# A change to a kernel

A Trainium2 kernel in Tile. Each change is traced through the code before it is run; then its result is given, and at the end why.

## The inputs

From the reference program:

~~~python
D_MODEL = 1024
BATCH = 1
SEQ = 512
DEPTH = 2
GRID_W = 64
CTX_LEN = 256
N_MIXERS = 2
N_ATTN_LAYERS = (DEPTH + N_MIXERS - 1) // N_MIXERS
N_RET_LAYERS = DEPTH // N_MIXERS
HEAD_DIM = 64
N_HEADS = D_MODEL // HEAD_DIM
N_KV_HEADS = N_HEADS // 4
GQA_GROUP = N_HEADS // N_KV_HEADS
WINDOW = 128
ATTN_BLOCK = 128
ATTN_PROJ = (N_HEADS + 2 * N_KV_HEADS) * HEAD_DIM
RET_HEADS = D_MODEL // 256
RET_QK_DIM = D_MODEL // RET_HEADS
RET_V_DIM = 2 * D_MODEL // RET_HEADS
RET_VWIDTH = 2 * D_MODEL
RET_CHUNK = 128
RET_PROJ = 2 * D_MODEL + 2 * RET_VWIDTH
D_FF = -(-8 * D_MODEL // (3 * 256)) * 256
ROPE_BASE = 10000.0
EPS = 1e-6
NEG_INF = -1e30
kernel_name = 'hybrid_swa_sink_retention_dit'
_drawn_inputs = setup_inputs
def setup_inputs(seed: int = 0) -> dict:
    key = jax.random.key(seed)
    ks = jax.random.split(key, 19)
    f32 = jnp.float32
    def nrm(k, shape, scale):
        return jax.random.normal(k, shape, f32) * scale
    gamma = 1.0 - 2.0 ** (-5.0 - np.arange(RET_HEADS))
    decay_init = jnp.asarray(np.log(gamma / (1.0 - gamma)), dtype=f32)
    return {
        'x': nrm(ks[0], (BATCH, SEQ, D_MODEL), 1.0),
        'c': nrm(ks[1], (BATCH, D_MODEL), 1.0),
        'ctx': nrm(ks[2], (BATCH, CTX_LEN, D_MODEL), 1.0),
        'c_ctx': nrm(ks[3], (D_MODEL,), 1.0),
        'ada_w': nrm(ks[4], (DEPTH, D_MODEL, 6 * D_MODEL), 0.5 * D_MODEL ** -0.5),
        'ada_b': nrm(ks[5], (DEPTH, 6 * D_MODEL), 0.02),
        'norm1_g': 1.0 + nrm(ks[6], (DEPTH, D_MODEL), 0.02),
        'norm2_g': 1.0 + nrm(ks[7], (DEPTH, D_MODEL), 0.02),
        'ffn_w_in': nrm(ks[8], (DEPTH, D_MODEL, 2 * D_FF), D_MODEL ** -0.5),
        'ffn_w_out': nrm(ks[9], (DEPTH, D_FF, D_MODEL), D_FF ** -0.5),
        'attn_w_qkv': nrm(ks[10], (N_ATTN_LAYERS, D_MODEL, ATTN_PROJ), D_MODEL ** -0.5),
        'attn_q_norm': 1.0 + nrm(ks[11], (N_ATTN_LAYERS, HEAD_DIM), 0.02),
        'attn_k_norm': 1.0 + nrm(ks[12], (N_ATTN_LAYERS, HEAD_DIM), 0.02),
        'attn_sink': nrm(ks[13], (N_ATTN_LAYERS, N_HEADS), 0.5),
        'attn_w_o': nrm(ks[14], (N_ATTN_LAYERS, N_HEADS * HEAD_DIM, D_MODEL), (N_HEADS * HEAD_DIM) ** -0.5),
        'ret_w_qkvg': nrm(ks[15], (N_RET_LAYERS, D_MODEL, RET_PROJ), D_MODEL ** -0.5),
        'ret_decay_logit': decay_init[None, None, :] + nrm(ks[16], (N_RET_LAYERS, 2, RET_HEADS), 0.01),
        'ret_gn_g': 1.0 + nrm(ks[17], (N_RET_LAYERS, RET_VWIDTH), 0.02),
        'ret_w_o': nrm(ks[18], (N_RET_LAYERS, RET_VWIDTH, D_MODEL), RET_VWIDTH ** -0.5),
    }
def setup_inputs(seed=0):
    import zlib
    import numpy as np
    out = dict(_drawn_inputs(seed))
    spreads = {}
    factors = {'norm1_g': 7.681,
     'norm2_g': 6.412,
     'attn_q_norm': 8.0,
     'attn_k_norm': 8.0,
     'attn_sink': 8.0,
     'ret_gn_g': 8.0}
    for name, (base, spread) in spreads.items():
        noise = np.random.default_rng([zlib.crc32(name.encode()), seed]).standard_normal(out[name].shape)
        drawn = base * np.exp(spread * noise) if base else spread * noise
        out[name] = jnp.asarray(drawn.astype(out[name].dtype))
    for name, factor in factors.items():
        out[name] = (out[name] * factor).astype(out[name].dtype)
    return out
~~~

## The kernel

This version passes the check below. Parts that the changes do not touch are left out, as marked.

~~~python
import math
from contextlib import ExitStack
import concourse.bass as bass
import concourse.tile as tile
from concourse import mybir
from concourse._compat import with_exitstack
F32 = mybir.dt.float32
F32R = mybir.dt.float32r
BF16 = mybir.dt.bfloat16
AF = mybir.ActivationFunctionType
ALU = mybir.AluOpType
P = 128
D = 1024
KT = D // P
SX = 512
SC = 256
HD = 64
NH = 16
NKV = 4
DFF = 2816
FT = DFF // P
FFN_GROUPS = (2, 4, 4, 4, 4, 4)
RH = 4
# ... lines 24 to 30 stand in the diff
C_G = C_ADAB + 96
C_QG = C_G + 32
C_KG = C_QG + 1
C_SINK = C_KG + 1
C_DEC = C_SINK + 16
C_GN = C_DEC + 8
C_EPS = C_GN + 16
C_C = C_EPS + 1
N_SMALL = C_C + 16
NM = 7
# ... lines 41 to 43 left out
def dit_kernel(ctx, tc, xT, cT, crow, small, consts, masks, tabs0, tabs1, jtab, adaQ, adaN, adaT, wst, out):
    nc = tc.nc
    mult, add, sub = ALU.mult, ALU.add, ALU.subtract
# ... lines 47 to 50 left out
    cp = ctx.enter_context(tc.tile_pool(name="cp", bufs=1, reuse_waits="tile"))
    rp = ctx.enter_context(tc.tile_pool(name="rp", bufs=1, reuse_waits="tile"))
    psJ = ctx.enter_context(tc.tile_pool(name="psJ", bufs=1, reuse_waits="tile", space=PSUM))
    def T(pool, cols, tag, bufs, dt=F32):
        return pool.tile([P, cols], dt, tag=tag, bufs=bufs, name=tag)
    def pj(n=512):
        return T(psJ, 512, "pj", 2)[:, :n]
    sm_t = cp.tile([P, N_SMALL], F32, name="small_sb")
    cst = cp.tile([P, 256], F32, name="const_sb")
    nc.sync.dma_start(sm_t, small)
    ident, bd = cst[:, 0:128], cst[:, 128:256]
    ones = cp.tile([P, P], F32, name="ones_sb")
    nc.gpsimd.memset(ones, 1.0)
    eps = sm_t[:, C_EPS:C_EPS + 1]
    mods = {(l, s): cp.tile([P, 6, 8], F32, name=f"mod{l}{s}") for l in range(2) for s in range(2)}
# ... lines 66 to 68 left out
    nc.vector.tensor_scalar(gm2, sm_t[:, C_G:C_G + 32], -2.0, None, op0=mult)
    qk_gain = cp.tile([P, 2], F32, name="qk_gain")
    nc.vector.tensor_scalar(qk_gain[:, 0:1], sm_t[:, C_QG:C_QG + 1], -0.25, None, op0=mult)
    nc.vector.tensor_scalar(qk_gain[:, 1:2], sm_t[:, C_KG:C_KG + 1], -2.0, None, op0=mult)
    nsink = cp.tile([P, NH], F32, name="nsink")
    nc.vector.tensor_scalar(nsink, sm_t[:, C_SINK:C_SINK + NH], -1.0, None, op0=mult)
    order = mybir.DependencyInfo(mybir.DependencyClass.NoSync, mybir.DependencyReason.DATA)
    turn = {"pre": None, "lnexp": [], "silu": []}
    def after(ins, others):
        for o in others:
            tc.add_manual_dep(ins.ins, o.ins.name, order, reason="table set turn")
    def ln_exp_turn():
        pre = nc.scalar.preload_act_table_set("natural_log_exp_and_others")
        after(pre, turn["silu"])
        turn.update(pre=pre, lnexp=[], silu=[])
    def lnexp(*args, **kw):
        ins = nc.scalar.activation(*args, **kw)
        after(ins, [turn["pre"]])
        turn["lnexp"].append(ins)
        return ins
    def silu(out_, in_):
        ins = nc.scalar.activation(out_, in_, AF.Silu)
        after(ins, turn["silu"][:1] or turn["lnexp"])
        turn["silu"].append(ins)
    def fold_gain(l, s, which, d0=0, d1=8):
        g0 = (2 * l + which) * 8
        nc.vector.scalar_tensor_tensor(acol[l, s, which][:, d0:d1], mods[l, s][:, 3 * which + 1, d0:d1], 1.0,
# ... lines 96 to 110 left out
    def next_w(pool, own=2, raw=None):
        raw = raw or w_raw()
        hi, lo = w_parts(pool, own)
        nc.scalar.copy(hi, raw)
        nc.vector.tensor_tensor(lo, raw, hi, op=sub)
        return hi, lo
    def mm3(o, w, x, first, last):
# ... lines 118 to 121 left out
        return nc.tensor.matmul(o, whi, xlo, start=False, stop=last)
# ... lines 123 to 125 left out
    def project_pair(ws, hs, os, between=None, at=2):
        for k in range(KT):
            for w, o in zip(ws, os):
                ins = mm3(o, (w[0][:, k * P:(k + 1) * P], w[1][:, k * P:(k + 1) * P]), hs[k], k == 0, k == KT - 1)
            if k == at and between:
                between([ins])
    def split(t, hi, lo):
        nc.scalar.copy(hi, t)
        return nc.vector.tensor_tensor(lo, t, hi, op=sub)
    def load_stream(s):
        res = []
        if s == 0:
            for k in range(KT):
                t = T(rp, 512, "res", 12)
                nc.sync.dma_start(t, xT[:, k, :])
                res.append(t)
        else:
            for k in range(0, KT, 2):
                t = T(rp, 512, "res", 12)
                nc.sync.dma_start(t.rearrange("p (a n) -> p a n", a=2), cT[:, k:k + 2, :])
                res += [t[:, 0:SC], t[:, SC:2 * SC]]
        return res
    def t_sq(n):
        return T(rp, 512, "sq", 2)[:, :n]
# ... lines 150 to 160 left out
    def add_square(s, k, t, c=slice(None), eng=nc.vector, tmp=t_sq, fresh=True):
# ... lines 162 to 166 left out
        ins = nc.scalar.activation(sq, t[:, c], AF.Square)
        eng.tensor_tensor(ssq[s][:, c], ssq[s][:, c], sq, op=add)
        return ins
    def rms(s, c=slice(None), bank=pj, behind=()):
        y = ssq[s][:, c]
        n = y.shape[1]
        tot = bank()[:, :n]
        after(nc.tensor.matmul(tot, ones, y, start=True, stop=True), behind)
        neg_half_rstd(y, t_sq(n), tot, D)
# ... lines 176 to 185 left out
    def modulate(l, s, which, k, res, h, c=slice(None), t=None, behind=()):
# ... lines 187 to 189 left out
        after(nc.vector.scalar_tensor_tensor(t, res[k][:, c], acol[l, s, which][:, k:k + 1], y, mult, mult), behind)
        hi, lo = h[0][:, c], h[1][:, c]
        b = mods[l, s][:, 3 * which, k:k + 1]
        nc.scalar.activation(hi, t, AF.Identity, bias=b)
        return nc.vector.scalar_tensor_tensor(lo, t, b, hi, add, sub)
    def norm_mod(l, s, which, res):
        h = []
        for k in range(KT):
            h.append(h_tiles(s))
            last = modulate(l, s, which, k, res, h[k])
        return h, last
    def gated_add(s, l, part, d, o, res):
        return nc.vector.scalar_tensor_tensor(res[d], o, mods[l, s][:, part, d:d + 1], res[d], mult, add)
    def cond_rows(pool):
        cr = T(pool, 2048, "crow", 1)
        nc.sync.dma_start(cr, crow.broadcast_to([P, 2048]))
        for i in range(2):
            silu(cr[:, i * 1024:(i + 1) * 1024], cr[:, i * 1024:(i + 1) * 1024])
        return cr
    def ada_tile(l, part, d, streams, cr, behind, room, w=None):
        j = part * 8 + d
        if w is None:
            w = T(room, 1024, "adaw", 1 if l else 3)
        (nc.gpsimd if l else nc.sync).dma_start(w, adaT[l, j])
        for s in streams:
            junk = T(rp, 1024, "y0", 1, BF16) if l else T(room, 1024, "junk", 1, BF16)
            after(nc.vector.tensor_tensor_reduce(junk, w, cr[:, s * 1024:(s + 1) * 1024], 1.0,
                                                 sm_t[:, C_ADAB + l * 48 + j:C_ADAB + l * 48 + j + 1], mult, add,
                                                 mods[l, s][:, part, d:d + 1]), behind)
    A = ExitStack()
    psA = A.enter_context(tc.tile_pool(name="psA", bufs=1, reuse_waits="tile", space=PSUM))
    hpool[0] = A.enter_context(tc.tile_pool(name="hA", bufs=1, reuse_waits="tile", side="right"))
    pT = lambda: T(psA, 512, "pT", 2)
    pO = lambda: T(psA, 512, "pO", 1)
    nc.sync.dma_start(cst, consts)
    def cond_columns(pool):
        t = T(pool, 256, "ccol", 1).rearrange("p (k c) -> p k c", c=32)
        nc.vector.memset(t, 0.0)
        silu(t[:, :, 0:2], sm_t[:, C_C:C_C + 16].rearrange("p (k s) -> p k s", s=2))
        return t
    ccol = cond_columns(hpool[0])
    ln_exp_turn()
    def unit_load(u):
        w = []
        for kk in range(4):
            w.append(T(st_p, 1024, "adan", 8))
            nc.sync.dma_start(w[kk], adaN[u, kk])
        return [t[:, a * 512:(a + 1) * 512] for t in w for a in range(2)]
    def ada_unit(u, w, bank=pT, ccol=ccol):
        part, d0 = u // 2, u % 2 * 4
        o = bank()[:, 0:P]
        for k in range(KT):
            for j in range(4):
                nc.tensor.matmul(o[32 * j:32 * j + 32, :], ccol[:, k, :], w[k][:, j * P:(j + 1) * P],
                                 start=k == 0, stop=k == KT - 1)
        rows = t_sq(P)
        nc.scalar.copy(rows, o)
        def finish():
            t = bank()[:, 0:P]
            nc.tensor.transpose(t, rows, ident)
            tv = t.rearrange("p (j c) -> p c j", c=32)
            for s in range(2):
                nc.vector.tensor_tensor(mods[0, s][:, part, d0:d0 + 4], tv[:, s, :],
                                        sm_t[:, C_ADAB + 4 * u:C_ADAB + 4 * u + 4], op=add)
        return finish
# ... lines 255 to 260 left out
    def ada_quarter(q, w, fill):
        o = pT()[:, 0:256]
        for part in range(2):
            for k2 in range(4):
                for j in range(4):
                    k = 2 * k2 + j // 2
                    c0 = (k % 4) * 256 + j % 2 * P
                    nc.tensor.matmul(o[32 * j:32 * j + 32, part * P:(part + 1) * P], ccol[:, k, :],
                                     w[2 * part + k // 4][:, c0:c0 + P], start=k2 == 0, stop=k2 == 3)
        rows = t_sq(256)
        nc.scalar.copy(rows, o)
        fill()
        t = pT()[:, 0:256]
        for part in range(2):
            nc.tensor.transpose(t[:, part * P:(part + 1) * P], rows[:, part * P:(part + 1) * P], ident)
        tv = t.rearrange("p (f h d c) -> p c h f d", f=2, h=2, d=2)
        bias = sm_t[:, C_ADAB:C_ADAB + 16].rearrange("p (f d) -> p f d", f=2)[:, :, 2 * q:2 * q + 2]
        def columns(s):
            col = mods[0, s][:, 0:2, 2 * q:2 * q + 2]
            nc.vector.tensor_tensor(col, tv[:, s, 0], bias, op=add)
            nc.vector.tensor_tensor(col, tv[:, s, 1], col, op=add)
# ... lines 282 to 296 left out
    def split_w(pool):
        wkv.append((T(pool, 1024, "whi", 2, F32R), T(pool, 1024, "wlo", 2, F32R)))
        nc.scalar.copy(wkv[-1][0], raw[len(wkv) - 1])
    def split_low():
        i = lows.pop(0)
# ... lines 302 to 304 left out
    res0 = [load_stream(0), None]
# ... lines 306 to 310 left out
    res0[1] = load_stream(1)
# ... lines 312 to 317 left out
    for i, mt in enumerate(mtmp):
# ... lines 319 to 323 left out
    kvv = [T(ps_v, 512, "kvv", 3) for _ in range(3)]
    def busy(n):
        nc.tensor.matmul(kvv[2][:, :n], ones, res0[0][0][:, :n], start=True, stop=True)
    def squares0(s):
        for k in range(KT):
            add_square(s, k, res0[s][k], tmp=(t_sq, lambda n: T(st_p, SC, "sc", 2)[:, :n])[s])
    def stats0(s):
        squares0(s)
        rms(s, bank=pT)
    def hidden0(s, *ks, between=()):
        y, ts = ssq[s], []
        for k in ks:
# ... lines 336 to 342 left out
            nc.scalar.activation(h[s][k][0], ts[-1], AF.Identity, bias=mods[0, s][:, 0, k:k + 1])
        for b in between:
            b()
        for k, t in zip(ks, ts):
            nc.vector.scalar_tensor_tensor(h[s][k][1], t, mods[0, s][:, 0, k:k + 1], h[s][k][0], add, sub)
    def keys(s, q):
        for j in range(2):
            o = kvx[j] if s == 0 else kvc[:, j * SC:(j + 1) * SC]
            for i, (a, b) in enumerate(((0, 0), (1, 0), (0, 1))):
                for k in (2 * q, 2 * q + 1):
                    last = nc.tensor.matmul(o, wkv[j][a][:, k * P:(k + 1) * P], h[s][k][b],
                                            start=k + i == 0 and (s == 0 or j == 0),
                                            stop=k == KT - 1 and i == 2, skip_group_check=s == 1)
        return last
    def values(s, q, tiles=None):
        first = None
        for t in tiles or ((0, 1, 2, 3), (4, 5))[s]:
            tok = slice((t - 4 * s) * P, (t - 4 * s) * P + P)
            o = kvv[t // 2][:, t % 2 * 256:t % 2 * 256 + 256]
            for k in (2 * q, 2 * q + 1):
                cs = slice((k % 4) * 256, (k % 4) * 256 + 256)
                (whi, wlo), (hi, lo) = wkv[2 + q // 2], h[s][k]
                for i, (a, b) in enumerate(((hi, whi), (hi, wlo), (lo, whi))):
                    ins = nc.tensor.matmul(o, a[:, tok], b[:, cs], start=k + i == 0 and t % 2 == 0,
                                           stop=k == KT - 1 and i == 2, skip_group_check=True)
                    first = first or ins
        return first
    with tc.manual_schedule(engines={mybir.EngineType.PE, mybir.EngineType.DVE, mybir.EngineType.Activation}):
# ... lines 371 to 378 left out
        keys(0, 0)
# ... lines 380 to 386 left out
        rms(1, bank=pT)
        keys(0, 1)
# ... lines 389 to 395 left out
        c1 = ada_quarter(3, wq[3], lambda: keys(1, 0))
# ... lines 397 to 399 left out
        keys(1, 1)
        hidden0(0, 6, 7)
        c1 = ada_unit(UNITS[0], wu[0])
        keys(0, 2)
# ... lines 404 to 409 left out
        for i, mt in enumerate(mtmp):
            nc.vector.tensor_copy(mask[:, 4 * i * P:4 * i * P + mt.shape[1]], mt)
        c1 = ada_unit(UNITS[2], wu[2])
        keys(1, 2)
        c1()
        keys(0, 3)
        last_key = keys(1, 3)
# ... lines 417 to 422 left out
    kn = [T(ap, 1024, "tt", TTB)[:, :512] for _ in range(3)]
    ksq = [T(ap, 656, "pr", PRB)[:, :512] for _ in range(3)]
    off_grid(ap, 16)
    for a, b, o in zip(kn, ksq, (kvx[0], kvc, kvx[1])):
        nc.scalar.activation(b, o, AF.Square)
        nc.scalar.activation(a, o, AF.Identity, scale=qk_gain[:, 1:2])
    def rope_key(t):
        yy = T(ap, 656, "pr", PRB)[:, :512]
# ... lines 431 to 434 left out
    def key_factor(i):
        tot = pT()
        nc.tensor.matmul(tot, bd, ksq[i], start=True, stop=True)
        y = T(ap, 656, "pr", PRB)[:, :512]
        neg_half_rstd(y, ksq[i], tot, HD)
        nc.vector.tensor_tensor(kn[i], kn[i], y, op=mult)
    def key_parts(e, src, tag="k", bufs=8):
        k1, k2 = T(akv, 512, tag, bufs, F32R), T(akv, 512, tag, bufs, F32R)
        src = src[64 * e:64 * e + 64, :]
        nc.scalar.copy(k1[0:64, :], src)
        nc.scalar.copy(k2[64:128, :], src)
# ... lines 446 to 450 left out
    def make_q(j, raw=None):
        w = next_w(ap, 1, raw)
        qs = T(ap, 48, "qs", 4)[:, 0:36].rearrange("p (f n) -> p f n", f=3)
        sqs, o = [], [None, None]
        def part(s, k0, k1):
# ... lines 456 to 459 left out
        def shape(s):
            n = NTOK[s]
            sq, qn = t_sq(n), t_hn(n)
# ... lines 463 to 476 left out
            nc.scalar.copy(qa[0:64, :], qn[0:64, :])
            nc.scalar.copy(qb[64:128, :], qn[64:128, :])
# ... lines 479 to 482 left out
        def norms():
            tot = pj(12)
            for s, sq in enumerate(sqs):
# ... lines 486 to 492 left out
            for e in range(2):
                hd = 2 * j + e
                nc.vector.tensor_scalar(ue[:, e], ue[:, e], nsink[:, hd:hd + 1], -4.0 / HD, op0=mult, op1=mult)
                stats[hd] = qs
        def first():
            part(0, 0, 5)
        def second():
            part(0, 5, KT)
            shape(0)
            part(1, 0, 3)
        def third():
            part(1, 3, KT)
# ... lines 505 to 507 left out
    q0 = make_q(0, q0_raw)
    with tc.manual_schedule(engines={mybir.EngineType.PE}):
        after(values(0, 2), [last_key])
# ... lines 511 to 529 left out
    for t in range(6):
        v = T(akv, 256, "v", 6)
        nc.scalar.copy(v, kvv[t // 2][:, t % 2 * 256:t % 2 * 256 + 256])
        vt.append(v)
    psS.close()
    psA2 = At.enter_context(tc.tile_pool(name="psA2", bufs=1, reuse_waits="tile", space=PSUM))
    pS = lambda n=512: T(psA2, 512, "S2", 3)[:, :n]
# ... lines 537 to 539 left out
    class Block:
        def __init__(self, g, s, b):
            self.g, self.s, self.b = g, s, b
            self.lk = list(range(max(0, b - 1), min(4, b + 2))) if s == 0 else []
            ck = [4, 5]
            self.keys = ck + self.lk if s == 0 and b == 3 else self.lk + ck
            self.pr, self.tt = [], []
        def score(self, i):
            g, s, b, n = self.g, self.s, self.b, len(self.keys) * P
            hd, nl = 4 * g + i, len(self.lk) * P
            if i % 2 == 0:
                self.st = T(ap, 16, "stat", 4)
            st, c = self.st, 2 * (b + 4 * s)
            qt = q[hd, s][:, b * P:(b + 1) * P]
            pt = T(ap, 656, "pr", PRB)[:, :n + 1]
            top = stats[hd][:, 1, c + hd % 2:c + hd % 2 + 1]
            nc.gpsimd.tensor_copy(pt[:, n:n + 1], top)
            lo, x0 = st[:, i % 2:i % 2 + 1], self.lk[0] * P if nl else 0
            if nl == 384:
                runs = [(nl, SC, 5 * P, [(0, SC, kc)]), (0, nl, 2 * P, [(0, nl, kx)])]
            elif nl == 0:
                runs = [(0, SC, 5 * P, [(0, SC, kc)])]
            elif b == 0:
                runs = [(0, n, 3 * P, [(0, nl, kx), (nl, SC, kc)])]
            else:
                runs = [(0, n, 0, [(0, SC, kc), (SC, nl, kx)])]
            for c0, w, m0, parts in runs:
                bank = pS()[:, :w]
# ... lines 568 to 574 stand in the diff
            if i % 2 == 0:
                return
            y = stats[hd][:, 0, c:c + 2]
            nc.vector.scalar_tensor_tensor(st[:, 2:4], st[:, 0:2], -1.0, y, mult, mult)
            for e in range(2):
                pt = self.pr[i - 1 + e]
                lnexp(pt, pt, AF.Exp, scale=y[:, e:e + 1], bias=st[:, 2 + e:3 + e], accum_out=st[:, 4 + e:5 + e])
            nc.vector.reciprocal(st[:, 6:8], st[:, 4:6])
# ... lines 583 to 602 stand in the diff
            if n % 2 and ki == n - 1:
                return t[:, 0:512].rearrange("p (j e q) -> p e j q", j=2, e=2)[:, e]
            return t.rearrange("p (j k e q) -> p k e j q", j=2, k=2, e=2)[:, ki % 2, e]
        def output(self):
            g, s, b = self.g, self.s, self.b
            O = pO()[:, :256]
            for ki, t in enumerate(self.keys):
                vg = vt[t][:, g * HD:(g + 1) * HD]
                f, l = ki == 0, ki == len(self.keys) - 1
                for e in range(2):
                    ins = nc.tensor.matmul(O[64 * e:64 * e + 64, :], vg, self.moving(ki, e), start=f, stop=l)
                    if f:
                        tc.add_manual_dep(ins.ins, self.last.ins.name, run_dep, reason="value products in one run")
            if g == NKV - 1:
                if b == 0:
                    for e in range(2):
                        o_t[s][2 * g + e] = h_tiles(s)
                for e in range(2):
                    hi, lo = o_t[s][2 * g + e]
                    cs = slice(b * P, b * P + P)
                    split(O[:, e * P:e * P + P], hi[:, cs], lo[:, cs])
                return
            if b % 2 == 0:
# ... lines 626 to 641 stand in the diff
            for bp in range(2):
                cs = slice(bp * 256, bp * 256 + 256)
                split(o_raw[g, 0, bp][:, e * 256:e * 256 + 256], hi[:, cs], lo[:, cs])
            o_t[0][2 * g + e] = (hi, lo)
            oc = t_h(1)
            split(o_raw[g, 1, 0][:, e * 256:e * 256 + 256], oc[:, 0:SC], oc[:, SC:])
            o_t[1][2 * g + e] = (oc[:, 0:SC], oc[:, SC:])
    for piece in make_q(1):
        piece()
# ... lines 651 to 654 left out
    dec = sm_t[:, C_DEC:C_DEC + 8]
# ... lines 656 to 667 left out
    for k in range(NTERM - 1, 0, -1):
        nc.vector.scalar_tensor_tensor(t3, t3, 1.0 / (2 * k + 1), t2, add, mult)
    nc.vector.scalar_tensor_tensor(t3, t3, 1.0, t1, add, mult)
    nc.vector.tensor_scalar(t1, dec, 0.0, None, op0=ALU.min)
    nc.vector.scalar_tensor_tensor(lg, t3, -2.0, t1, mult, add)
    dcol = cp.tile([P, 4, RH], F32, name="dcol")
    nc.vector.tensor_scalar(dcol[:, 0, :], lg[:, 0:4], 128.0, None, op0=mult)
    nc.vector.tensor_scalar(dcol[:, 1, :], lg[:, 4:8], 640.0, None, op0=mult)
# ... lines 676 to 694 stand in the diff
        raw, hi, lo = w_raw(), [], []
        for c in range(2):
            hi.append(T(akv, 512, "k", 8, F32R))
# ... lines 698 to 705 stand in the diff
        for k in range(k0, k1):
            mm3(begun[s, d], wo[d][k], o_t[s][k], k == 0, k == KT - 1)
        if k1 < KT:
            return None
# ... lines 710 to 721 stand in the diff
    At.close()
    AK.close()
    PLAIN, ADA_FROM = 2, 4
    WIDE = SX + SC
    THIRDS = (slice(0, 384), slice(384, WIDE))
# ... lines 727 to 744 stand in the diff
            ws = slice(c0 + k * P, c0 + (k + 1) * P)
            (whi, wlo), (xhi, xlo) = (t[:, ws] for t in b), a(k)
            for i, (p, r) in enumerate(((whi, xhi), (wlo, xhi), (whi, xlo))):
                nc.tensor.matmul(o, p, r, start=first and k + i == 0, stop=k == 3 and i == 2,
                                 skip_group_check=not first)
    def quarter_sums(g, u):
        l_, r_ = slice(0, 512), slice(512, 1024)
        nc.vector.tensor_tensor(g[:, l_], u[:, l_], g[:, l_], op=sub)
# ... lines 753 to 758 left out
    psF = F.enter_context(tc.tile_pool(name="psF", bufs=1, reuse_waits="tile", space=PSUM))
    Q = ExitStack()
    hq = Q.enter_context(tc.tile_pool(name="hq", bufs=1, reuse_waits="tile", side="right"))
    fp = F.enter_context(tc.tile_pool(name="fp", bufs=1, reuse_waits="tile"))
    quarter = lambda: T(hq, 768, "aq", 20, F32R)
    parts = lambda t: (t[:, 0:384], t[:, 384:768])
    bank = lambda n: T(psF, 512, n, 2)[:, 0:384]
    fp32 = [T(ep, 2 * WIDE, "act", 5) for _ in range(4)]
    tm = [fp32[k % 4][:, k // 4 * WIDE:(k // 4 + 1) * WIDE] for k in range(KT)]
    A = {(k, 0): parts(T(ep, 768, "aq", 8, F32R)) for k in range(KT)}
    A.update({(k, 1): parts(quarter()) for k in range(KT)})
    def latent_shape():
        h1 = THIRDS[0]
        for k in range(KT):
            t, b, (hi, lo) = tm[k], mods[0, 0][:, 3, k:k + 1], A[k, 0]
            nc.vector.scalar_tensor_tensor(t[:, 0:SX], xr[k], acol[0, 0, 1][:, k:k + 1], ssq[0], mult, mult)
            nc.scalar.activation(hi, t[:, h1], AF.Identity, bias=b)
            nc.vector.scalar_tensor_tensor(lo, t[:, h1], b, hi, add, sub)
    def context_shape(behind):
        rms(1, behind=behind)
        for k in range(KT):
            for s, c in ((0, slice(0, SX)), (1, slice(SX, WIDE))):
                t = tm[k][:, c]
                if s:
                    nc.vector.scalar_tensor_tensor(t, cres[k], acol[0, 1, 1][:, k:k + 1], ssq[1], mult, mult)
                nc.scalar.activation(t, t, AF.Identity, bias=mods[0, s][:, 3, k:k + 1])
# ... lines 785 to 810 left out
    def project_half(w, i, tag):
        o = bank(tag)
# ... lines 813 to 824 left out
    def first_two(w, w1):
        a, ts = new_act(), []
        for i in range(2):
            X, Y = bank("X"), bank("Y")
            project_pair(w, [A[k, i] for k in range(KT)], (X, Y), None if i else context_shape)
            t = t_sq(384)
# ... lines 831 to 838 left out
    def ada_next(behind):
        if ada_q and f >= ADA_FROM:
            ada_tile(*ada_q.pop(0), cr, [behind], fp)
    def seven():
# ... lines 843 to 856 left out
        if cr:
            ada_next(half)
        X, Y, Z = bank("X"), bank("Y"), bank("Z")
        c11, c12, c22, c21 = t_hn(384), t_hn(384), t_sq(384), t_sq(384)
        a = new_act()
        product(Y, operand["11"], b11, 0, True)
        nc.scalar.copy(c11, Y)
# ... lines 864 to 867 left out
        nc.scalar.copy(c12, Y)
        product(Z, operand[1], t1, 0, True)
        nc.scalar.copy(c21, Z)
        product(Y, operand[3], b3, 0, False)
        nc.scalar.copy(c22, Y)
# ... lines 873 to 879 left out
    streams = ((0, xr, slice(0, SX)), (1, cres, slice(SX, WIDE)))
    def square_and_stats(s, d, t):
        add_square(s, d, t, eng=(nc.vector, nc.gpsimd)[s])
# ... lines 883 to 889 left out
    def output(acts, final):
        gsz = len(acts)
        nd = 1024 // (gsz * P)
        w = []
        def one(s, res, c, d):
            while len(w) * nd <= d:
                w.append(spare_w() if final and len(w) == 2 else next_w(fp, 1, raw_turn()))
            wd = w[d // nd]
            o = bank("Z")[:, 0:SC] if s else pj()
            for k in range(gsz):
                c0 = k * nd * P + (d % nd) * P
                mm3(o, (wd[0][:, c0:c0 + P], wd[1][:, c0:c0 + P]),
                    (acts[k][:, c], acts[k][:, c.start + WIDE:c.stop + WIDE]), k == 0, k == gsz - 1)
            ins = gated_add(s, 0, 5, d, o, res)
            if cr and not final and s == 0 and d % 2:
                ada_next(ins)
            if final:
                square_and_stats(s, d, res[d])
        if final:
            for st in streams:
                for d in range(KT):
                    one(*st, d)
        else:
            for d in range(KT):
                for st in streams:
                    one(*st, d)
    def unit(u):
        w = [T(hq, 768, "aq", 20)[:, 0:512] for _ in range(KT - 4 * (u == 11))]
# ... lines 918 to 920 left out
        for k in range(KT):
            nc.sync.dma_start(w[k], adaN[u, k // 2][:, k % 2 * 512:k % 2 * 512 + 512])
# ... lines 923 to 929 left out
    cr = None
    latent_shape()
    first = first_two([next_w(fp, 1), next_w(fp, 1)], [next_w(fp, 1), spare_w()])
    columns = cond_columns(hq)
    ends = [unit(10), unit(11)]
    token_sums()
    f, prev = 0, None
    for gsz in FFN_GROUPS:
        acts = []
        for i in range(gsz):
            if f < PLAIN:
                acts.append(first[f])
                if f == 1:
                    ends.pop(0)()
            else:
                if f == PLAIN:
                    last_sum()
                a, end = seven()
                acts.append(a)
                if f == PLAIN:
                    ends.pop(0)()
                    cr = cond_rows(fp)
                if i or f == PLAIN + 2:
                    ada_next(end)
            if i == 0 and prev is not None:
                output(prev, False)
            f += 1
        prev = acts
    assert not ada_q
    Q.close()
    H = ExitStack()
    hpool[0] = H.enter_context(tc.tile_pool(name="hR", bufs=1, reuse_waits="tile", side="right"))
    wsel[0] = 0
    output(prev, True)
# ... lines 964 to 971 left out
    qa = R.enter_context(tc.tile_pool(name="qa", bufs=1, reuse_waits="tile"))
    qp = R.enter_context(tc.tile_pool(name="qp", bufs=1, reuse_waits="tile"))
    W4 = lambda n: T(psR, 512, n, 2)
    h_sum = [(T(hS, 512, "sA", 16, F32R), T(hS, 512, "sA", 16, F32R)) for _ in range(KT)]
    h_first = [T(hpool[0], 512, "aq", 12, F32R) for _ in range(4)]
    h_rest = [(T(hpool[0], 512, "aq", 12, F32R), T(hpool[0], 512, "aq", 12, F32R)) for _ in range(4)]
# ... lines 978 to 995 left out
    def token_sums(hm, part, sh2, sums, behind=()):
        q1, q2 = HALVES
        shift = mods[1, 0][:, part]
        nc.vector.tensor_tensor(sh2[:, 0:4], shift[:, 0:4], shift[:, 4:8], op=add)
        for k in range(4):
            t1, t2 = hm[k], hm[k + 4]
            after(nc.vector.scalar_tensor_tensor(t2[:, q2], t1[:, q2], sh2[:, k:k + 1], t2[:, q2], add, add), behind)
# ... lines 1003 to 1005 left out
            for i, t in enumerate((t2, t1)):
                last = split(t, *sums[2 * k + i])
        return last
# ... lines 1009 to 1013 left out
    def latent_norm(ks, behind=()):
        b, y = mods[1, 0], ssq[0]
        for k in ks:
            hm.append(t_qk(F32))
            t = hm[k]
            after(nc.vector.scalar_tensor_tensor(t, xr[k], acol[1, 0, 0][:, k:k + 1], y, mult, mult), behind)
# ... lines 1020 to 1024 left out
    def context_norm(behind):
        rms(1, bank=pj, behind=behind)
        h, last = norm_mod(1, 1, 0, cres)
        h_ctx.extend(h)
        return last
    def context_half(i):
        return lambda k: h_ctx[4 * i + k]
    def product_q(o, a, w, first):
        for k in range(4):
            xhi, xlo = a(k)
            for e in range(2):
                ws = slice(k * 256 + e * P, k * 256 + e * P + P)
                for i, (p, r) in enumerate(((w[0], xhi), (w[1], xhi), (w[0], xlo))):
                    ins = nc.tensor.matmul(o[:, e * SC:(e + 1) * SC], p[:, ws], r, start=first and k + e + i == 0,
                                           stop=k == 3 and i == 2, skip_group_check=True)
        return ins
    def product_v(os, a, w, first, tiles=(0, 1)):
        for t in tiles:
            o = os[t]
            tok = slice(t * P, t * P + P)
            for k in range(4):
                whi, wlo = (p[:, k % 2 * 512:k % 2 * 512 + 512] for p in w[k // 2])
                xhi, xlo = (x[:, tok] for x in a(k))
                for i, (p, r) in enumerate(((xhi, whi), (xhi, wlo), (xlo, whi))):
                    ins = nc.tensor.matmul(o, p, r, start=first and k + i == 0, stop=k == 3 and i == 2,
                                           skip_group_check=not first)
        return ins
    def rope_pair(o, cos1, sin1):
        res = []
        for op, f0, f1 in ((sub, cos1, sin1), (add, sin1, cos1)):
            a, b = t_hn(SX), t_sq(SX)
# ... lines 1056 to 1062 left out
    def strips(hd, behind=()):
        jt = T(qp, 1152, "rj", 1)
        nc.sync.dma_start(jt, jtab)
        lf, lb = lg[:, hd:hd + 1], lg[:, 4 + hd:5 + hd]
        nlb = dcol[:, 3, hd:hd + 1]
        dx, dcx, dt_ = T(qa, 896, "dx", 1), T(qa, 640, "dcx", 1), t_hn(256)
        after(lnexp(dx[:, 512:896], jt[:, 128:512], AF.Exp, scale=lf), behind)
        lnexp(dx[:, 0:384], jt[:, 0:384], AF.Exp, scale=nlb, bias=dcol[:, 2, hd:hd + 1])
# ... lines 1071 to 1074 left out
        lnexp(dcx, jt[:, 0:640], AF.Exp, scale=lf, bias=dcol[:, 0, hd:hd + 1])
        for c in (slice(0, 320), slice(320, 640)):
            e = t_hn(320)
            lnexp(e, jt[:, c], AF.Exp, scale=nlb, bias=dcol[:, 1, hd:hd + 1])
# ... lines 1079 to 1084 left out
    def first_weights_v(hd):
        return [split_chunk(chunk(chunk_base + 16 * hd + 4 + i)) for i in range(2)]
    def values_first(w):
        Y = [W4("Z"), W4("Z")]
        ins = product_v(Y, quarter_of("11"), w, True, (0,))
        product_v(Y, quarter_of("11"), w, True, (1,))
        vt = [T(rp, 512, "res", 12) for _ in range(4)]
        for t in range(2):
            nc.scalar.copy(vt[t], Y[t])
        return w, Y, vt, ins
# ... lines 1095 to 1101 left out
    b11, Yv, vt, ins = values_first(b11)
    normed = context_norm([ins])
    for hd in range(RH):
        bq = chunk_base + 16 * hd
        bv, bg = bq + 4, bq + 8
        def other_values():
# ... lines 1108 to 1112 left out
            c = cv if hd else context_values(b11)
            product_v(c, context_half(1), b21, False)
            vt.extend((T(rp, 512, "y0", 1), T(qp, 512, "vc", 1)))
            for t in range(2):
                nc.scalar.copy(vt[4 + t], c[t])
        if hd == 0:
            other_values()
        k11, k21 = split_chunk(chunk(bq)), split_chunk(chunk(bq + 1))
        if hd == 0:
# ... lines 1122 to 1125 left out
        kt, qt = [[T(qa, 512, "gate", 4) for _ in range(2)] for _ in range(2)]
        halves = lambda o: enumerate((o[:, 0:SC], o[:, SC:2 * SC]))
        product_q(Y, quarter_of("11"), k11, True)
        for e, o in halves(Y):
            nc.scalar.copy(kt[e][:, HALVES[0]], o)
# ... lines 1131 to 1149 left out
        for e, o in halves(Y):
            nc.scalar.copy(qt[e][:, HALVES[0]], o)
        product_q(Y2, quarter_of(1), w1, True)
        for e, o in halves(Y2):
            nc.scalar.copy(qt[e][:, HALVES[1]], o)
        product_q(Y, quarter_of(3), w3, False)
        for e, o in halves(Y):
            nc.vector.tensor_tensor(qt[e][:, HALVES[1]], qt[e][:, HALVES[1]], o, op=add)
        product_q(Y2, quarter_of(4), w22, False)
        for e, o in halves(Y2):
            nc.vector.tensor_tensor(qt[e][:, HALVES[0]], qt[e][:, HALVES[0]], o, op=add)
        product_q(Y, quarter_of("22"), w4, False)
        for e, o in halves(Y):
            nc.scalar.copy(kt[e][:, HALVES[1]], o)
        qh = rope_pair(qt, cos1, sin1)
        if hd:
# ... lines 1166 to 1181 left out
        gate = [T(qa, 512, "gate", 4) for _ in range(4)]
        product_v(Yv, quarter_of(2), w2, False)
        for t in range(2):
            nc.scalar.copy(gate[t], Yv[t])
        product_v(Yv, quarter_of(3), w3, False)
        for t in range(2):
            nc.scalar.copy(gate[2 + t], Yv[t])
        def last_values(t):
            product_v(Yv, quarter_of("22"), w4, False, (t,))
            nc.scalar.copy(vt[2 + t], Yv[t])
# ... lines 1192 to 1233 left out
        last = hd == RH - 1
# ... lines 1235 to 1238 left out
        if hd:
# ... lines 1240 to 1256 left out
        if not last:
            dx, dcx = strips(hd + 1)
# ... lines 1259 to 1262 left out
        yt = [(t_qk(), t_qk()) for _ in range(4)]
        def transposes(i):
            if not tps:
                tps.extend((W4("X"), W4("X"), W4("Y"), W4("Y")))
            for n in (2 * i, 2 * i + 1):
                for e in range(4):
                    nc.tensor.transpose(tps[e][:, n * P:(n + 1) * P], gate[n][:, e * P:(e + 1) * P], ident)
        def turned(c):
            for e, (hi, lo) in enumerate(yt):
                gn = sm_t[:, C_GN + hd * 4 + e:C_GN + hd * 4 + e + 1]
# ... lines 1273 to 1276 left out
        if last:
# ... lines 1278 to 1283 left out
        if not last:
            b11, Yv, vt, ins = values_first(first_weights_v(hd + 1))
# ... lines 1286 to 1289 left out
        wpos[0] = chunk_base + 16 * hd + 12
        w = []
        def out_tile(d, c, tags="XY"):
            while len(w) * 2 <= d:
                w.append(next_w(qp))
# ... lines 1295 to 1299 left out
            return nc.vector.scalar_tensor_tensor(xr[d][:, c], oo, mods[1, 0][:, 2, d:d + 1], xr[d][:, c], mult, add)
        if hd < RH - 1:
# ... lines 1302 to 1304 left out
        w += [next_w(qp) for _ in range(4)]
# ... lines 1306 to 1309 left out
        def first_weights(room, behind=()):
            raw = w_raw()
            hi, lo = room()
            ahead.append((hi, lo))
            after(nc.scalar.copy(hi, raw), behind)
# ... lines 1315 to 1317 left out
        hm = [T(hM, 512, "hm", 8) for _ in range(KT)]
        off_grid(hX, 16)
        hx = [(T(hX, 512, "hx", 16, F32R), T(hX, 512, "hx", 16, F32R)) for _ in range(KT)]
        off_grid(hX, 48)
        done = []
        def second_norm(k, c, behind=()):
            return modulate(1, 0, 1, k, xr, hx[k], c, hm[k][:, c], behind)
        ln_exp_turn()
        for i, c in ((0, HALVES[1]), (1, HALVES[0])):
            for d in range(KT):
                ins = out_tile(d, c, "XY" if i else "jZ")
                add_square(0, d, xr[d], c, eng=(nc.vector, nc.gpsimd)[i], fresh=i == 0)
# ... lines 1330 to 1336 left out
                if i == 1 and d > 1:
                    done.append(second_norm(d - 2, HALVES[1], [ins]))
                if i == 1 and d > 3:
                    after(ins, done[d - 4:d - 3])
        done += [second_norm(k, HALVES[1]) for k in (KT - 2, KT - 1)]
        for _ in range(2):
            first_weights(hW_parts, done[5:6])
    def second_half(behind):
        rms(0, HALVES[0], behind=behind)
# ... lines 1346 to 1349 left out
    psF = F.enter_context(tc.tile_pool(name="psF", bufs=1, reuse_waits="tile", space=PSUM))
    fa = F.enter_context(tc.tile_pool(name="fa", bufs=1, reuse_waits="tile"))
    fp = F.enter_context(tc.tile_pool(name="fp", bufs=1, reuse_waits="tile"))
# ... lines 1353 to 1355 left out
    sA = [(T(fp, 512, "sA", 16, F32R), T(fp, 512, "sA", 16, F32R)) for _ in range(KT)]
# ... lines 1357 to 1362 left out
    def finish(go, uo):
        act, t = new_act(), t_hn(SX)
        silu(t, go)
        nc.vector.tensor_tensor(t, t, uo, op=mult)
        split(t, *act)
        return act
# ... lines 1369 to 1381 left out
    def seven():
# ... lines 1383 to 1391 left out
        X, Y, Z = (T(psF, 512, n, 2)[:, 0:SC] for n in "XYZ")
# ... lines 1393 to 1415 left out
    def output(acts, final):
        gsz = len(acts)
        nd = 1024 // (gsz * P)
        w = []
        for d in range(KT):
            while len(w) * nd <= d:
                w.append(next_w(fp, 4))
            wd = w[d // nd]
            o = pj()
            for k in range(gsz):
                c0 = k * nd * P + (d % nd) * P
                mm3(o, (wd[0][:, c0:c0 + P], wd[1][:, c0:c0 + P]), acts[k], k == 0, k == gsz - 1)
            gated_add(0, 1, 5, d, o, xr)
            if final:
                nc.sync.dma_start(out[:, d, :], xr[d])
# ... lines 1431 to 1451 left out
def _weight_stream(np, qkv, wo0, ffn_in, ffn_out, qkvg, wo1):
# ... lines 1453 to 1466 left out
    def ffn(w_in, w_out):
        def output(f0, gsz):
            nd = 1024 // (gsz * P)
            rows = w_out[f0 * P:(f0 + gsz) * P].reshape(gsz, P, D).transpose(1, 0, 2)
            for i in range(D // (nd * P)):
                ch.append(rows[:, :, i * nd * P:(i + 1) * nd * P].reshape(P, 1024))
# ... lines 1473 to 1484 left out
    for hd in range(RH):
# ... lines 1486 to 1491 left out
        rows = wo1[512 * hd:512 * hd + 512].reshape(4, P, D).transpose(1, 0, 2)
# ... lines 1493 to 1504 left out
def _tables(np):
# ... lines 1506 to 1517 left out
    cr, sr, cc, sc = _angles(np, 64)
# ... lines 1519 to 1521 left out
    cr, sr, cc, sc = _angles(np, 256)
# ... lines 1523 to 1529 left out
def _layout(np, x, c, ctx, c_ctx, ada_w, ada_b, norm1_g, norm2_g, ffn_w_in, ffn_w_out, attn_w_qkv,
# ... lines 1531 to 1548 left out
    adaN = np.ascontiguousarray(ada_w[0].reshape(4, 2, P, 12, 512).transpose(3, 0, 2, 1, 4).reshape(12, 4, P, D))
# ... lines 1550 to 1555 left out
def kernel(**inputs):
# ... lines 1557 to 1562 left out
    for name, a in arrs.items():
        arrays[f"in_{name}_dram"] = a
        args.append(nc.dram_tensor(f"in_{name}_dram", a.shape, mybir.dt.from_np(a.dtype),
                                   kind="ExternalInput").ap())
    args.append(nc.dram_tensor("out_0_dram", (P, KT, SX), F32, kind="ExternalOutput").ap())
# ... lines 1568 to 1572 left out
~~~

## The check

Each version is built for the chip and then run in the instruction-level simulator with its race detector on. The run must end, and the outputs must be finite and agree with the reference within bounds. A version can fail by a data race, a semaphore race, a deadlock, NaN or inf, wrong values, a read of memory that it has not written, or a refusal by the build. The simulator fills memory that was never written with NaN and refuses most reads of bytes that still belong to an earlier tile. Tile gives a tile its slot at its first write; tiles of one tag take their slots in the order in which the code first writes them, while other ready work may be reordered; a deadlock over slots is found when the kernel is built.

## Change 1, to the kernel above

~~~diff
--- before.py
+++ after.py
@@ -24,7 +24,7 @@
 EPS = 1e-6
 UNITS = (4, 5, 8, 6)
 WO_ORDER = [(0, d) for d in range(3, KT)] + [(1, d) for d in range(4, KT)]
-WO_ADA = {(0, 3): 1, (0, 4): 2, (0, 5): 2, (0, 6): 2, (0, 7): 1}
+LAG = 2
 SPLIT_AT = (2, 4)
 HALVES = (slice(0, 256), slice(256, 512))
 C_ADAB = 0
@@ -568,7 +568,7 @@
                 for p0, pw, kk in parts:
                     for r in range(2):
                         keys = kk[g][r] if kk is kc else kk[g][r][:, x0:x0 + pw]
-                        nc.tensor.matmul(bank[:, p0:p0 + pw], qt, keys, start=r == 0, stop=r == 1)
+                        self.scored = nc.tensor.matmul(bank[:, p0:p0 + pw], qt, keys, start=r == 0, stop=r == 1)
                 nc.vector.tensor_tensor_reduce(pt[:, c0:c0 + w], bank, mask[:, m0:m0 + w], 1.0, top, add, ALU.min, lo)
                 top = lo
             self.pr.append(pt)
@@ -583,20 +583,21 @@
             for e in range(2):
                 pt = self.pr[i - 1 + e]
                 nc.gpsimd.tensor_scalar(pt[:, :n], pt[:, :n], st[:, 6 + e:7 + e], 1.0, op0=mult, op1=mult)
-        def turn(self, kis, heads, eng):
+        def turn(self, kis, heads, eng, behind=()):
             tp = pT()
             for i, (ki, hd) in enumerate((ki, hd) for ki in kis for hd in heads):
-                nc.tensor.transpose(tp[:, i * P:(i + 1) * P], self.pr[hd][:, ki * P:(ki + 1) * P], ident)
+                ins = nc.tensor.transpose(tp[:, i * P:(i + 1) * P], self.pr[hd][:, ki * P:(ki + 1) * P], ident)
+                if i == 0:
+                    after(ins, behind)
             while len(self.tt) <= kis[0] // 2:
                 self.tt.append(T(ap, 1024, "tt", TTB))
             dst = self.tt[kis[0] // 2][:, heads[0] * 256:heads[0] * 256 + 512]
             self.last = nc.scalar.copy(dst, tp) if eng == 0 else nc.vector.tensor_copy(dst, tp)
-        def turns(self):
+        def turns(self, p, behind):
             n = len(self.keys)
-            for p in range(2):
-                for ki in range(0, n - 1, 2):
-                    self.turn((ki, ki + 1), (2 * p, 2 * p + 1), ki // 2 % 2)
-            if n % 2:
+            for ki in range(0, n - 1, 2):
+                self.turn((ki, ki + 1), (2 * p, 2 * p + 1), ki // 2 % 2, () if ki else behind)
+            if p and n % 2:
                 self.turn((n - 1,), (0, 1, 2, 3), 0)
         def moving(self, ki, e):
             n, t = len(self.keys), self.tt[ki // 2]
@@ -626,16 +627,6 @@
                 o_raw[g, s, b // 2] = T(rp, 512, "res", 12)
             dst = o_raw[g, s, b // 2].rearrange("p (e b q) -> p e b q", e=2, b=2)[:, :, b % 2, :]
             nc.vector.tensor_copy(dst, O.rearrange("p (e q) -> p e q", e=2))
-    def attend(g, s, b, *fills):
-        blk = Block(g, s, b)
-        for i in range(4):
-            blk.score(i)
-        for f in fills[:1]:
-            f()
-        blk.turns()
-        for f in fills[1:]:
-            f()
-        blk.output()
     def split_o(g):
         for e in range(2):
             hi, lo = t_h(0), t_h(0)
@@ -676,19 +667,9 @@
     nc.vector.tensor_scalar(dcol[:, 2, :], lg[:, 4:8], 384.0, None, op0=mult)
     nc.vector.tensor_scalar(dcol[:, 3, :], lg[:, 4:8], -1.0, None, op0=mult)
     latent, context = ([(s, b) for b in range(n)] for s, n in ((0, 4), (1, 2)))
-    for g in range(NKV - 1):
-        for i, (s, b) in enumerate(latent + context):
-            attend(g, s, b)
-            if i in (1, 3):
-                for piece in make_q(2 * g + 2 + i // 3):
-                    piece()
-            if (g, i) == SPLIT_AT:
-                split_o(0)
-                split_o(1)
-    split_o(2)
-    xr = load_stream(0)
-    cres = load_stream(1)
-    streams = ((0, xr), (1, cres))
+    streams = []
+    def load_streams():
+        streams.extend(((0, load_stream(0)), (1, load_stream(1))))
     def cut(w):
         return [tuple(t[:, k * P:(k + 1) * P] for t in w) for k in range(KT)]
     def key_room_w():
@@ -698,8 +679,7 @@
             lo.append(T(akv, 512, "k", 8, F32R))
             split(raw[:, 512 * c:512 * c + 512], hi[c], lo[c])
         return [(hi[k // 4][:, k % 4 * P:k % 4 * P + P], lo[k // 4][:, k % 4 * P:k % 4 * P + P]) for k in range(KT)]
-    wo = [cut(next_w(ap, 1)), cut(next_w(ap, 1)), key_room_w(), cut(next_w(ap, 1))]
-    begun = {}
+    wo, begun = [], {}
     def out_part(s, d, k0, k1, bank=pj):
         if k0 == 0:
             begun[s, d] = bank(NTOK[s])
@@ -710,12 +690,58 @@
         ins = gated_add(s, 0, 2, d, begun[s, d], streams[s][1])
         add_square(s, d, streams[s][1][d])
         return ins
-    early = [(0, 0, 0, 3), (0, 0, 3, 6), (1, 0, 0, KT), (1, 1, 0, KT), (1, 2, 0, KT), (0, 1, 0, 6)]
-    for (s, b), part in zip(context + latent, early):
-        fills = [lambda: out_part(*part)]
-        if (s, b) == latent[-1]:
-            fills.append(lambda: out_part(1, 3, 0, KT, pS))
-        attend(NKV - 1, s, b, *fills)
+    def unit_half(u, c):
+        part, o, w = u // 2, pT()[:, 0:P], []
+        for k in range(4 * c, 4 * c + 4):
+            w.append(T(ap, 512, "q", 9))
+            nc.sync.dma_start(w[-1], adaN[u, k // 2][:, k % 2 * 512:k % 2 * 512 + 512])
+        for k in range(4):
+            for j in range(4):
+                nc.tensor.matmul(o[32 * j:32 * j + 32, :], ccol[:, 4 * c + k, :], w[k][:, j * P:(j + 1) * P],
+                                 start=k == 0, stop=k == 3)
+        rows = t_sq(P)
+        nc.scalar.copy(rows, o)
+        def finish():
+            t = pT()[:, 0:P]
+            nc.tensor.transpose(t, rows, ident)
+            tv = t.rearrange("p (j c) -> p c j", c=32)
+            for s in range(2):
+                col = mods[0, s][:, part, 4:8]
+                nc.vector.tensor_tensor(col, tv[:, s, :], col if c else sm_t[:, C_ADAB + 4 * u:C_ADAB + 4 * u + 4], op=add)
+        ends.append(finish)
+    ends = []
+    end = lambda: ends.pop(0)()
+    weight = lambda room=None: wo.append(room() if room else cut(next_w(ap, 1)))
+    steps = {}
+    for g in range(NKV - 1):
+        a, b = make_q(2 * g + 2), make_q(2 * g + 3)
+        for r, fs in ((0, a[0:1]), (2, a[1:2]), (3, a[2:4]), (5, b[0:1]), (8, b[1:2]), (9, b[2:3]), (10, b[3:4])):
+            steps[12 * g + r] = list(fs)
+    steps[34].append(lambda: split_o(0))
+    steps[35] = [lambda: split_o(1), weight]
+    last = {1: [lambda: split_o(2), load_streams, lambda: unit_half(7, 0)], 2: [lambda: out_part(0, 0, 0, 4), end],
+            3: [lambda: unit_half(7, 1), weight], 4: [lambda: out_part(0, 0, 4, 6), end],
+            5: [lambda: unit_half(9, 0), lambda: weight(key_room_w)], 6: [end, lambda: out_part(1, 0, 0, KT)],
+            7: [lambda: unit_half(9, 1), weight], 8: [end, lambda: out_part(1, 1, 0, KT)],
+            10: [lambda: out_part(1, 2, 0, KT)], 11: [lambda: out_part(0, 1, 0, 3)],
+            12: [lambda: out_part(0, 1, 3, 6)], 13: [lambda: out_part(1, 3, 0, KT, pS)]}
+    steps.update({12 * (NKV - 1) + r: fs for r, fs in last.items()})
+    blocks = [Block(g, s, b) for g in range(NKV) for s, b in (latent + context if g < NKV - 1 else context + latent)]
+    for i in range(2 * len(blocks) + LAG):
+        behind = ()
+        if i < 2 * len(blocks):
+            blk = blocks[i // 2]
+            blk.score(i % 2 * 2)
+            behind = [blk.scored]
+            blk.score(i % 2 * 2 + 1)
+        j = i - LAG
+        if j >= 0:
+            blk = blocks[j // 2]
+            blk.turns(j % 2, behind)
+        for f in steps.get(i, ()):
+            f()
+        if j >= 0 and j % 2:
+            blk.output()
     out_part(0, 2, 0, 6, pS)
     for d in range(3):
         out_part(0, d, 6, KT)
@@ -727,18 +753,14 @@
     E = ExitStack()
     ep = E.enter_context(tc.tile_pool(name="ep", bufs=1, reuse_waits="tile"))
     wo_p = A.enter_context(tc.tile_pool(name="wo", bufs=1, reuse_waits="tile"))
-    ada_wo = [(part, d) for part in (3, 4) for d in range(4, KT)]
     for wsel[0] in (0, 2, 3, 1):
         wo.append(cut(next_w(wo_p)))
-    cr = cond_rows(wo_p)
+    (_, xr), (_, cres) = streams
     for s, d in WO_ORDER:
-        ins = out_part(s, d, 0, KT)
-        for _ in range(WO_ADA.get((s, d), 0)):
-            ada_tile(0, *ada_wo.pop(0), (0, 1), cr, [ins], wo_p)
+        out_part(s, d, 0, KT)
         if (s, d) == (1, 4):
             ln_exp_turn()
             rms(0)
-    assert not ada_wo
     A.close()
     def product(o, a, b, c0, first):
         for k in range(4):
~~~

### Trace

1. The diff, hunk by hunk.
 - Constants: `WO_ADA` goes and `LAG = 2` arrives.
 - `score`: the last matmul is kept as `self.scored`.
 - `turn`/`turns`: one head pair `p` per call, the first transpose optionally `after` a score. It touches `pT` (2 banks), `pr` and `tt`.
 - `attend` is removed; it ran four scores, first fill, turns, other fills, output.
 - The group loop, `split_o(2)` and the stream loads are removed. `load_streams` is a function now (`res`, 12 slots).
 - `wo` starts empty and is filled by `weight`.
 - `unit_half` is new: `q` tiles (9), a `pT` bank, `sq` rows, `ccol`, `mods[0, s][:, part, 4:8]`.
 - `steps`, `last`, `blocks` and one lagged loop replace the calls.
 - The `ada_wo` work and the `cond_rows` call go; `xr` and `cres` come from `streams`.

2. `turns(p, behind)`. For a block with n=5, `p=0` turns ki (0,1) and (2,3) for heads 0 and 1. `p=1` does the same for heads 2 and 3, then `turn((n-1,), (0, 1, 2, 3), 0)`. Are all halves of `tt` filled before the products? `dst` covers columns `heads[0]*256` to +512, so the two calls fill 0:512 and 512:1024, and the odd tile gets 512 columns. `moving` reads exactly these, and `self.last` is the copy of the `p=1` call. It closes.

3. Can the new edge from a score to a transpose close a circle? `behind` names only the first head's last score matmul of step i. That matmul needs `S2` banks, not a `pr` slot. At n=5 the heads 0 and 1 of `pr` stay live until the `p=1` call, so eight tiles are wanted around step 2b+3. The value of `PRB` stands in left-out lines, so no fault is shown here.

4. `make_q` is now called for j=2 to 7 before the loop, and `w = next_w(ap, 1, raw)` runs at the call. Does the weight stream change order? The raw chunks come as q2..q7, then wo0, wo1, the key-room one and wo3 (steps 35, 39, 41, 43), the same sequence as before. Six splits are traced before the readers of the first, so later ones wait for slots; their readers need no later weight, and ready work may pass the blocked copies. The slot count of `w_parts` is left out. No circle is visible.

5. `steps[34].append(...)`: the key 34 is 12*2+10, set from `r = 10` at g=2, so it exists. `steps[35]` is a fresh key, and `last` covers 37 to 49. The loop has 24 blocks: `2*24+2 = 50` trips, i = 0..49. Every step key runs once.

6. `unit_half(7, 0)` at step 37. `adaN[u, k // 2][:, k % 2 * 512 ...]` is the layout `unit_load` slices, and `ccol[:, 4*c+k]` matches it. Unit 7 gives part 3, columns 4:8, bias at `C_ADAB+28`, which is 8*3+4; unit 9 gives part 4 and 36. Those are the eight entries that `ada_wo` wrote. The c=0 half writes the sum with bias and the c=1 half adds `col`; both run on VectorE with one PSUM input. The Trainium skill's PSUM page gives `first_mm` a reach of one bank times the written quadrants, so the four column groups j, each at 32 partitions, do not clear each other. It closes.

7. `rows` takes an `sq` slot at 37, 39, 41 and 43, and `end` at 38, 40, 42 and 44 transposes it before the next one. At 42 and 44 `end` stands before `out_part(1, ...)`, and at 44 its `add_square` wants `sq` too. No more than two slots are needed at once.

8. The output weights: `out_part(0,0,0,4)` at 38 uses `wo[0]` (35); `(1,1)` at 44 uses `wo[1]` (39); `(1,2)` at 46 uses `wo[2]` (41); `(1,3)` at 49 uses `wo[3]` (43). Each is appended before use.

9. Now who writes the attention sums before `split_o` reads them? The loop order inside a trip is `blk.turns(j % 2, behind)`, then `for f in steps.get(i, ()): f()`, then `if j >= 0 and j % 2: blk.output()`. So a step's functions come before the output of the same trip. Block m is scored at i=2m and 2m+1, and its output comes at i = 2m+1+2 = 2m+3.
 - Group 0 ends with block 5, output at 13; `split_o(0)` is at 34. Written.
 - Group 1 ends with block 11, output at 25; `split_o(1)` is at 35. Written.
 - Group 2 is blocks 12..17: latent b=0..3, then context b=0 and b=1. Block 16 has its output at 35, block 17 at 37.

10. `split_o(2)` is the first entry of `last[1]`, so its step is 36+1 = 37. In trip 37, j=35, the block is `blocks[17]` = (g=2, s=1, b=1). The code runs `turns(1, ...)`, then `split_o(2)`, then `output()` of block 17. Is the half that block 17 writes read by `split_o`? `output` writes `o_raw[g, s, b // 2]` viewed as `p (e b q)` at `b % 2`; for b=1 these are columns 128:256 and 384:512 of `o_raw[2, 1, 0]`. `split_o` does `split(o_raw[g, 1, 0][:, e * 256:e * 256 + 256], ...)`, columns 0:256 and 256:512, both halves. The tile object exists, because block 16 made it with `if b % 2 == 0`, so no missing key stops the trace. Columns 128:256 and 384:512 of it are unwritten in program order when they are read.

11. Could the scheduler put the output first? The dependencies come from the traced access order: the read is traced first, so the later write of block 17 is ordered behind the read, not the other way. In the replaced code `split_o(2)` came after the whole group loop, so block 17's output preceded it; that order is gone and no edge replaces it.

12. What do the bytes hold? `o_raw` uses tag `res` with 12 slots in `rp`. `load_stream(0)` takes 8 of them and `load_stream(1)` 4, so all twelve were written before attention and `o_raw[2, 1, 0]` sits in a used slot. The two column ranges still belong to an earlier tile, and the ScalarE copy in `split` reads them.

13. The other moved reads: `out_part(1, 0, 0, KT)` at 42 needs `o_t[1][6]` and `[7]` from blocks 18 and 19, output at 39 and 41. The outputs of blocks 20..23 come at 43..49, and the latent tails k=6,7 follow the loop. These are in order.

14. Weighing: steps 3 and 4 leave possible waits whose constants are not printed. Steps 10 to 12 give a fault certain on every schedule, since the trace order itself puts the read before the only write of those columns. The forecast is a refused read of bytes still belonging to an earlier tile, at `split_o(2)` on the context sums of group 2.

Verdict before the run: it reads memory that it has not written, or goes out of bounds (chance of passing: 4 in 100).

### Result

The version read memory that it had not written, or went out of bounds.

~~~text
RuntimeError: Attempt to read data for sbuf tensor res_3338 (id: 452) accessed memory that's potentially conflicting with
  - res_154 (line 55, id: 46)
~~~

## Trying a fix

Step 10 found it: `split_o(2)` runs in trip 37 before block 17's output. `res_3338` is likely `o_raw[2, 1, 0]`, whose unwritten columns still belong to `res_154`. The split has to follow that output; `load_streams` moves with it, so slot reuse stays behind the last reads.

~~~diff
--- before.py
+++ after.py
@@ -720,5 +720,5 @@
     steps[34].append(lambda: split_o(0))
     steps[35] = [lambda: split_o(1), weight]
-    last = {1: [lambda: split_o(2), load_streams, lambda: unit_half(7, 0)], 2: [lambda: out_part(0, 0, 0, 4), end],
+    last = {1: [lambda: unit_half(7, 0)], 2: [lambda: split_o(2), load_streams, lambda: out_part(0, 0, 0, 4), end],
             3: [lambda: unit_half(7, 1), weight], 4: [lambda: out_part(0, 0, 4, 6), end],
             5: [lambda: unit_half(9, 0), lambda: weight(key_room_w)], 6: [end, lambda: out_part(1, 0, 0, KT)],
~~~

Block 17's output closes trip 37, so the split in trip 38 reads columns that are all written. Its first reader, `out_part(0, 0, 4, 6)`, comes in trip 40, and the streams are first used in trip 42. The `res` and `h` first writes keep their order among themselves. The remaining risk is a later fault that the early stop hid: the new `unit_half` work. Chance of passing: 80 in 100.

The patched version passed the check.

The pass confirms that trip 38 is late enough for `split_o(2)`, and the hidden fault that the forecast feared did not show; nothing was run on a chip. The patch cures the fault. It gives up one trip of lead for the split and the stream loads, which are now traced behind the first loads of `unit_half`. Tracing `blk.output()` ahead of the step functions is another place to mend; no run tested it.

## Why change 1 failed

Tile orders a read and a write of the same bytes as the code traces them, so a read traced before its producer cannot be mended by a wait. Before the change, `split_o(2)` followed the whole group loop, and `attend` ended with `blk.output()`. By the code a chip would be harmed: `split` would copy stale bytes into `oc` for the second context block's attention output.

The trace in hindsight. The forecast was right. Step 10 decided it, and steps 9, 11 and 12 supplied the trip numbers, the lost order and the old owner of the slot. The recount agrees: 2*17+3 = 37, step 36+1 = 37, and 8+4 = 12 `res` tiles. Steps 3 and 4 rested on left-out lines, the value of `PRB` and the slots of `w_parts`; both doubts are settled for this check, since the patched version keeps those lines and builds. The trace named no second fault, and the passing run showed none.

To carry over. When straight-line calls become a lagged loop with work attached to step numbers, compute for each attached reader the trip in which its last producer runs. The reader may not stand in an earlier trip, and when both fall in one trip check which the loop body traces first.
